# A change to a kernel

A Trainium2 kernel in raw Bass. Each change is traced through the code before it is run; then its result is given, and at the end why.

## The inputs

From the reference program:

~~~python
D_MODEL = 2048
BATCH = 1
SEQ = 256
DEPTH = 2
PLE_DIM = 256
N_BRANCH = 3
BRANCH_W = D_MODEL // 2
W_A = BRANCH_W
S5_GROUP = 16
S5_GROUPS = W_A // S5_GROUP
S5_STATE = 64
S5_DT_MIN = 0.001
S5_DT_MAX = 0.1
W_B = BRANCH_W
HY_ORDER = 2
HY_EMB = 33
HY_FF = 64
HY_DECAY_TARGET = 0.01
HY_FAST_DECAY = 0.3
HY_SLOW_DECAY = 1.5
MLA_HEADS = BRANCH_W // 128
MLA_NOPE = 128
MLA_ROPE = 64
MLA_V = 128
MLA_Q_LORA = D_MODEL // 4
MLA_KV_LORA = D_MODEL // 4
W_C = MLA_HEADS * MLA_V
ROPE_BASE = 10000.0
Q_BLOCK = 128
LN_EPS = 1e-5
RMS_EPS = 1e-6
DEEPNORM_ALPHA = (2 * DEPTH) ** 0.25
DEEPNORM_BETA = (8 * DEPTH) ** -0.25
SPLIT_SIZES = (W_A, W_A, 3 * W_B, W_B, MLA_Q_LORA, MLA_KV_LORA, MLA_ROPE, W_C,
               N_BRANCH * D_MODEL, D_MODEL)
N_IN = sum(SPLIT_SIZES)
kernel_name = "hybrid_s5_hyena_mla_deepnorm_encoder"
~~~

The reference program's inputs, by name, type and shape:

~~~text
x: float32 [1, 256, 2048]
p: float32 [2, 1, 256, 256]
positions: int32 [1, 256]
w_in: float32 [2, 2048, 16448]
s5_lambda_re: float32 [2, 2, 64, 64]
s5_lambda_im: float32 [2, 2, 64, 64]
s5_log_dt: float32 [2, 2, 64]
s5_b_re: float32 [2, 2, 64, 64, 16]
s5_b_im: float32 [2, 2, 64, 64, 16]
s5_c_re: float32 [2, 2, 64, 16, 64]
s5_c_im: float32 [2, 2, 64, 16, 64]
s5_d: float32 [2, 1024]
s5_w_glu: float32 [2, 1024, 1024]
s5_b_glu: float32 [2, 1024]
hy_conv_w: float32 [2, 3, 3072]
hy_conv_b: float32 [2, 3072]
hy_w1: float32 [2, 33, 64]
hy_b1: float32 [2, 64]
hy_w2: float32 [2, 64, 64]
hy_b2: float32 [2, 64]
hy_freq: float32 [2, 2, 64]
hy_w3: float32 [2, 64, 4096]
hy_b3: float32 [2, 4096]
hy_bias: float32 [2, 2, 1024]
mla_q_norm: float32 [2, 512]
mla_w_uq: float32 [2, 512, 1536]
mla_kv_norm: float32 [2, 512]
mla_w_ukv: float32 [2, 512, 2048]
w_lift: float32 [2, 3, 1024, 2048]
w_out: float32 [2, 2048, 2048]
w_ple: float32 [2, 256, 2048]
ln_g: float32 [2, 2048]
ln_b: float32 [2, 2048]
~~~

## The kernel

This version passes the check below. Parts that the changes do not touch are left out, as marked.

~~~python
import math
from contextlib import ExitStack
import numpy as np
import concourse.bass as bass
from concourse import mybir
F32 = mybir.dt.float32
F32R = mybir.dt.float32r
I32 = mybir.dt.int32
ALU = mybir.AluOpType
ACT = mybir.ActivationFunctionType
AX = mybir.AxisListType.X
P = 128
T = 256
D = 2048
DT = D // P
DEPTH = 2
W = 1024
WT = W // P
# ... lines 19 to 21 left out
DIRS = 2
PAIRS = 4
COLS = WT * DIRS * PAIRS
CHUNKS = 4
CW = 512
STEP = 4
HOPS = T // STEP
SEG = HOPS + 2
# ... lines 30 to 37 left out
SCALE = 192 ** -0.5
# ... lines 39 to 48 left out
B_AX = 0
B_S5 = B_AX + 8
# ... lines 51 to 61 left out
B_OUT = B_WPLE + 1
assert B_OUT + 16 == BLOCKS and all(b % 2 == 0 for b in (B_S5, B_LIFT0, B_LIFT, B_PLE, B_OUT0, B_OUT))
UNSPLIT = (11, 12, 14)
SPLITS = BLOCKS - UNSPLIT[2]
NEXT = BLOCKS
# ... lines 67 to 73 stand in the diff
    "hyc":  [4, 4, 6, 4, 18, 18, 18, 18],
    "lift": [4, 4, 4, 4, 0, 0, 0, 0],
    "ple":  [5, 5, 8, 8, 2, 2, 2, 2],
# ... lines 77 to 83 stand in the diff
def nth(layer, stage, bank, n):
    before = sum(FILLS[s][bank] for s in STAGES[:STAGES.index(stage)])
    return layer * PER_LAYER[bank] + (before + 1) + n
def read_out(layer, stage, bank, n):
    return nth(layer, stage, bank, n) + 1
def columns(*parts):
    at, out = 0, {}
# ... lines 91 to 94 left out
LP, LP_N = columns(("lam_re", COLS), ("lam_im", COLS), ("log_dt", COLS), ("d", WT), ("b_glu", WT),
                   ("conv_w0", 24), ("conv_w1", 24), ("conv_w2", 24), ("conv_b", 24), ("hy_bias", 16),
# ... lines 97 to 103 stand in the diff
    def did(self, ins):
        ins.then_inc(self.sem, 1)
        self.n += 1
    def wait(self, back=0):
        self.eng.wait_ge(self.sem, self.base + (self.n - back))
# ... lines 109 to 118 left out
def trunk(nc, x, blocks, lp, ln, bc, w1, w2, b3, decay, feats, pT, pos, angles, consts, out):
    with ExitStack() as ctx:
        def sb(name, cols, parts=P, dt=F32):
            return ctx.enter_context(nc.sbuf_tensor(name, [parts, cols], dt))
        def sem(name):
            return ctx.enter_context(nc.semaphore(name))
# ... lines 125 to 128 left out
        CON = sb("CON", CP_N)
        PAR = sb("PAR", LP_N)
        LNP = sb("LNP", 2 * DT)
        ANG = sb("ANG", 2)
# ... lines 133 to 139 stand in the diff
        def area(at, n):
            return ARENA[:, at * T:(at + n) * T]
# ... lines 142 to 145 left out
        def split(ap, n):
            return ap.rearrange("p (n w) -> p n w", n=n)
        def con(name):
            return CON[:, CP[name][0]:CP[name][1]]
# ... lines 150 to 158 left out
        ident, ones, half_pi, token4 = con("ident"), con("ones"), ANG[:, 1:2], con("token4")
# ... lines 160 to 164 left out
        U4 = area(73, 8)
# ... lines 166 to 176 stand in the diff
        LRAW, GRAW = area(65, 3)[:, 0:640], area(68, 3)[:, 0:640]
# ... lines 178 to 209 left out
        def tiles(buf, at, n, w=T):
            return buf[:, at:at + n * w].rearrange("p (n w) -> p n w", w=w)
        bank = [ctx.enter_context(nc.psum_tensor(f"bank{b}", [P, CW], F32)) for b in range(8)]
# ... lines 213 to 219 left out
        psum_free = [sem(f"psum_free{b}") for b in range(8)]
        x_loaded = [sem(f"x_loaded{i}") for i in range(GROUPS)]
        consts_loaded, pos_loaded, params_loaded, bc_loaded = sem("consts_loaded"), sem("pos_loaded"), sem("params_loaded"), sem("bc_loaded")
        setup_step, zeroed, b3_free = sem("setup_step"), sem("zeroed"), sem("b3_free")
        late_loaded = sem("late_loaded")
        b3_loaded, b3_cleared = sem("b3_loaded"), sem("b3_cleared")
        dec_loaded, dec_free = sem("dec_loaded"), sem("dec_free")
        dve_step, act_step = sem("dve_step"), sem("act_step")
        rope_arg, rope_ready = sem("rope_arg"), sem("rope_ready")
        half_angles, tanh_ready = sem("half_angles"), sem("tanh_ready")
# ... lines 230 to 236 stand in the diff
        gelu_ready, z_ready, glu_done = sem("gelu_ready"), sem("z_ready"), sem("glu_done")
# ... lines 238 to 246 left out
        var_ready, res_ready = sem("var_ready"), sem("res_ready")
# ... lines 248 to 253 stand in the diff
                return layer * (BLOCKS // 2) + (BLOCKS // 2 + 1)
            return layer * (BLOCKS // 2) + (block_ // 2 + 1) + turn * (per // 2)
        def split_number(layer, block_, turn=0, per=0):
# ... lines 257 to 271 left out
        def make_wh(act, half, layer, *which):
            act.wait_ge(w_loaded[slot(which[0], half)], load_number(layer, *which) * 16)
            for q in (2 * half, 2 * half + 1):
                act.wait_ge(parts_used[q], split_number(layer, *which))
                nc.scalar.activation(wh[q], raw(which[0], q), ACT.Copy).then_inc(wh_ready[q], 1)
# ... lines 277 to 287 left out
        def _(sp):
            flat = blocks.rearrange("l b h p n -> (l b h) p n")
# ... lines 290 to 295 left out
            with sp.Fori(1, DEPTH * HALVES // RING) as turn:
                for s in range(RING):
                    sp.wait_ge(w_used[s], turn * 2)
                    sp.dma_start(slots[s], flat[turn * RING + s]).then_inc(w_loaded[s], 16)
            for s in range(2):
                sp.wait_ge(w_used[s], DEPTH * HALVES // RING * 2)
                sp.dma_start(slots[s], flat[s]).then_inc(w_loaded[s], 16)
            for i in range(GROUPS):
                for b in (2 * i, 2 * i + 1):
                    sp.wait_ge(psum_free[b], read_out(DEPTH - 1, "out", b, 1))
# ... lines 306 to 308 left out
        def _(pool):
# ... lines 310 to 312 left out
            pool.dma_start(PAR[:], lp[0]).then_inc(params_loaded, 16)
            pool.wait_ge(x_loaded[GROUPS - 1], 16)
            pool.dma_start(CON[:], consts).then_inc(consts_loaded, 16)
            pool.sem_inc(y4_free, 1)
            with pool.Fori(0, DEPTH) as layer:
                pool.wait_ge(xh_ready, layer * GROUPS + GROUPS)
# ... lines 319 to 342 stand in the diff
                pool.dma_start(FE[0:33, :], feats).then_inc(late_loaded, 16)
                for c in range(CHUNKS):
                    if c:
                        pool.wait_ge(psum_free[7], read_out(layer, "hyc", 7, hyc((c - 1) // 2, "taps", (c - 1) % 2, 7)))
                    else:
                        pool.wait_ge(b3_cleared, layer + 1)
                    pool.sem_inc(b3_free, 1)
                    for d in range(2):
                        pool.dma_start(B3[64 * d:64 * d + 1, :], b3[layer, c, d:d + 1, :]).then_inc(b3_loaded, 16)
                    if c == 0:
                        pool.wait_ge(psum_full[5], nth(layer, "mla", 5, 8))
                    elif c == 2:
                        pool.wait_ge(psum_free[7], read_out(layer, "hyc", 7, hyc(0, "inv", 1, 7)))
                    pool.sem_inc(dec_free, 1)
# ... lines 357 to 359 left out
                pool.dma_start(PAR[:], lp[layer + 1]).then_inc(params_loaded, 16)
                pool.dma_start(PTI, pT[layer]).then_inc(late_loaded, 16)
                pool.wait_ge(late_loaded, layer * 64 + 64)
        def round_phase(dve, st, src, k, r, last=None):
# ... lines 364 to 375 left out
        def _(dve):
# ... lines 377 to 425 left out
            with dve.Fori(0, DEPTH) as layer:
# ... lines 427 to 505 left out
                for r in range(2):
                    for d in range(2):
                        for raw_, tab, n in ((LRAW, LE, 4), (GRAW, GT, 5)):
                            src = raw_[:, r * 5 * COLS:(r * 5 + n) * COLS].rearrange("p (k c d q) -> p d c q k", k=n, d=2, q=PAIRS)[:, d]
                            dst = tab.rearrange("p (c r d q k) -> p r d c q k", r=2, d=2, q=PAIRS, k=n)[:, r, d]
                            if (d == 0) == (n == 4):
                                src = src[:, :, :, ::-1]
# ... lines 513 to 517 left out
                v.memset(rts[:, 0:PAIRS, 0:1], 0.0)
                st.did(v.memset(rts[:, PAIRS:8, HOPS - 1:HOPS], 0.0))
# ... lines 520 to 526 stand in the diff
                with dve.Fori(0, WT) as ct:
                    st.enter(ct, DVE_S5_STEPS)
# ... lines 529 to 532 left out
                    wl_for = lambda j, q: make_wl_quarter(q, layer, B_S5 + j + 1, ct, 8)
# ... lines 534 to 546 left out
                    wl_for(0, 0)
                    st.did(v.tensor_tensor(terms(half(T2, 0), 4), br, l_i, ALU.mult))
# ... lines 549 to 569 stand in the diff
                    st.did(v.tensor_scalar(half(T2, 1), half(T2, 0), MAGIC, -MAGIC, ALU.add, ALU.add))
                    wl_for(1, 1)
                    add_block(0)
                    st.wait()
                    v.tensor_tensor(half(CS, 1), half(T2, 1), half(T2, 0), ALU.subtract).then_inc(frac_ready, 1)
                    st.did(v.tensor_tensor(terms(T1, 5), cr, g_r, ALU.mult))
                    dve.wait_ge(frac_ready, layer * WT + (ct + 1))
                    wl_for(1, 2)
# ... lines 578 to 625 stand in the diff
                    st.wait()
                    for d in range(2):
                        way = slice(None) if d == 0 else slice(None, None, -1)
                        seg = slice(d * T, (d + 1) * T)
# ... lines 630 to 642 left out
                    v.tensor_tensor(state(0), by_seg(half(V, 0)), by_seg(half(T2, 1)), ALU.subtract).then_inc(s_ready, 1)
                    wl_for(6, 2)
                    v.tensor_tensor(state(1), by_seg(half(T2, 0)), by_seg(half(V, 1)), ALU.add).then_inc(s_ready, 1)
                    wl_for(6, 3)
                    dve.wait_ge(s_ready, layer * (2 * WT) + (ct * 2 + 2))
                    wl_for(7, 0)
                    add_block(6)
                    for q in range(1, 4):
                        wl_for(7, q)
# ... lines 652 to 658 stand in the diff
                    free(v.tensor_scalar(rs, bank[4 + i][:, 0:T], 1 / 512, 1e-6, ALU.mult, ALU.add), 4 + i)
# ... lines 660 to 674 left out
                def rotate(x1, x2, n, o1, o2, t1, t2):
# ... lines 676 to 678 left out
                    st.did(v.tensor_tensor(o1, t1, t2, ALU.subtract)); st.wait()
# ... lines 680 to 984 left out
        def _(act):
# ... lines 986 to 992 left out
            for i in range(GROUPS):
                act.wait_ge(x_loaded[i], 16)
                a.activation(group(XH, i), group(RES, i), ACT.Copy).then_inc(xh_ready, 1)
            with act.Fori(0, DEPTH) as layer:
                st = Steps(act, act_step, layer, ACT_STEPS)
                full = lambda b, s, n: act.wait_ge(psum_full[b], nth(layer, s, b, n))
                out_of = lambda b, s, n: act.wait_ge(psum_free[b], read_out(layer, s, b, n))
                free = lambda ins, b: ins.then_inc(psum_free[b], 1)
# ... lines 1001 to 1004 left out
                a.activation(S[9], S[5], ACT.Tanh, scale=0.5).then_inc(tanh_ready, 1)
                a.activation(S[10], S[6], ACT.Sin, scale=0.5).then_inc(tanh_ready, 1)
                a.activation(S[11], S[8], ACT.Sin, bias=half_pi, scale=-0.5).then_inc(tanh_ready, 1)
                for m in range(WT):
# ... lines 1009 to 1012 left out
                    by_step = UP[m].rearrange("p (t c) -> p t c", t=STEP)
# ... lines 1014 to 1037 stand in the diff
                    split_high(0)
                    evict(0)
# ... lines 1040 to 1049 stand in the diff
                    st.did(a.activation(cos_, sin_, ACT.Abs))
                    a.activation(sin_, sin_, ACT.Sin, scale=-2 * PI_LOW)
# ... lines 1052 to 1054 left out
                    rts = RT.rearrange("p (n c) -> p n c", c=HOPS)
                    rate = lambda at: R4[:, bass.ds(ct * 8 + at, PAIRS)].unsqueeze(2).to_broadcast([P, PAIRS, HOPS - 1])
# ... lines 1057 to 1083 stand in the diff
                a.activation(SQ, PROJ[:, 24 * T:32 * T], ACT.Square).then_inc(sq_ready, 1)
                act.wait_ge(s_ready, layer * (2 * WT) + 2 * WT)
                for ct in range(WT):
                    act.wait_ge(y_loaded, layer * (128 * WT) + 128 * (ct + 1))
                    a.activation(Ut[:, ct, :].rearrange("p (c t) -> p c t", t=STEP),
                                 U4[:, ct * T:(ct + 1) * T].rearrange("p (t c) -> p c t", t=STEP), ACT.Gelu_apprx_tanh).then_inc(gelu_ready, 1)
# ... lines 1090 to 1230 left out
        def _(pe):
# ... lines 1232 to 1236 left out
            with pe.Fori(0, DEPTH) as layer:
                def take_bank(b, stage, n):
                    pe.wait_ge(psum_free[b], nth(layer, stage, b, n))
                def out_of(b, stage, n):
                    pe.wait_ge(psum_free[b], read_out(layer, stage, b, n))
                def done(ins, b):
                    ins.then_inc(psum_full[b], 1)
                pending = []
                def release(ins):
                    if pending:
                        ins.then_inc(*pending.pop(0))
# ... lines 1248 to 1305 left out
                def gated_block(stage, g, p, x, y, *which):
                    b = 0 if p < 4 else 2
                    if p in (0, 4):
                        for t in range(2):
                            take_bank(b + t, stage, lifted(stage, b + t, g))
                    token_block(b, y if b else x, p - 4 if b else p, 2 if b else 4, *which)
                def wide_half(b, half, *which):
                    for i in range(8):
                        q = half * 2 + i // 4
                        if i % 4 == 0:
                            pe.wait_ge(w_used[slot(which[0], half)], load_number(layer, *which) * 2 + (i // 4 - 1))
                            if which[0] == B_AX:
                                pe.wait_ge(xl_ready, layer * GROUPS + (q + 1))
                        h, l = (buf[q][:, i % 4 * P:(i % 4 + 1) * P] for buf in (wh, wl))
                        k = half * 8 + i
                        ins = mm(bank[b][:, :], h, xx[:, :, k, :], start=(k == 0), stop=(k == DT - 1), skip_group_check=True)
                        release(ins)
                        ins = mm(bank[b][:, 0:T], l, xh[:, k, :], start=False, stop=(k == DT - 1), skip_group_check=True)
                        if i == 3:
                            ins.then_inc(parts_used[q], 1)
                        elif i < 7:
                            release(ins)
                    pending.append((parts_used[q], 1))
                    return ins
                def wide_block(b, *which):
                    wide_half(b, 0, *which)
                    done(wide_half(b, 1, *which), b)
                for m in range(WT):
                    take_bank(m % 2, "ax", m // 2)
                    wide_block(m % 2, B_AX + m)
                settle()
# ... lines 1337 to 1419 stand in the diff
                    pe.wait_ge(sq_ready, layer + 1)
                    take_bank(4 + i, "mla", 0)
# ... lines 1422 to 1426 left out
                for k in range(WT):
                    w = unsplit(B_GLU + k // 2)
                    pe.wait_ge(gelu_ready, layer * WT + (k + 1))
                    for m in range(WT):
                        if k == 0 and m % 2 == 0:
                            take_bank(m // 2, "glu", 0)
                        at = (k % 2 * WT + m) * P
# ... lines 1434 to 1629 left out
                for g in range(GROUPS):
# ... lines 1631 to 1636 left out
                    for j in range(4) if g < 3 else range(3):
                        which = B_OUT + 4 * g + j if g or j else B_OUT0
                        for q in range(4):
                            part_made(q, which)
                            first = out_step(2 * g, 0, 4 * j + q, q)
# ... lines 1642 to 1660 left out
                for g in range(GROUPS):
                    for b in (2 * g, 2 * g + 1):
                        take_bank(b, "out", 1)
                    for m in range(4 * g, 4 * g + 4):
                        b = 2 * g + m // 2 % 2
                        for t in range(2):
                            at = (m % 2 * 2 + t) * P
# ... lines 1668 to 1670 left out
def block_of(tiles_):
    return np.concatenate(tiles_, axis=1)
def column_tiles(w, cols):
    return [w[k:k + P, cols] for k in range(0, w.shape[0], P)]
def weight_blocks(w_in, w_glu, w_uq, w_ukv, w3, w_lift, w_ple, w_out):
# ... lines 1676 to 1682 stand in the diff
    out += [block_of(column_tiles(w_in, np.tile(np.arange(32), 4) + c_kr + 32 * i)) for i in range(2)]
    out += [block_of(column_tiles(w_in, seg(z, m))) for z in (a_z, b_z, c_z) for m in range(WT)]
# ... lines 1685 to 1688 left out
    for half in range(2):
# ... lines 1690 to 1693 left out
    for half in range(2):
# ... lines 1695 to 1715 left out
def shape_constants():
    con = np.zeros((P, CP_N), np.float32)
    def put(name, a):
        con[:, CP[name][0]:CP[name][1]] = a
# ... lines 1720 to 1722 left out
    order = np.concatenate([np.arange(P), 255 - np.arange(P)])
# ... lines 1724 to 1727 left out
    put("isin", -np.sin(ang.T)[:P, by_parity] / T)
# ... lines 1729 to 1735 stand in the diff
    n_ch = 2 * W
# ... lines 1737 to 1744 left out
def kernel(x, p, positions, w_in, s5_lambda_re, s5_lambda_im, s5_log_dt, s5_b_re, s5_b_im, s5_c_re, s5_c_im,
# ... lines 1746 to 1760 left out
    con, angles, feats, decay = shape_constants()
# ... lines 1762 to 1772 left out
        ln.append(np.concatenate([feature_tiles(i[k][l]) for k in ("ln_g", "ln_b")], axis=1))
# ... lines 1774 to 1797 left out
~~~

## The check

Each version is built for the chip and then run in the instruction-level simulator with its race detector on. The run must end, and the outputs must be finite and agree with the reference within bounds. A version can fail by a data race, a semaphore race, a deadlock, NaN or inf, wrong values, a read of memory that it has not written, or a refusal by the build. The simulator fills memory that was never written with NaN and refuses most reads of bytes that still belong to an earlier tile.

## Change 1, to the kernel above

~~~diff
--- before.py
+++ after.py
@@ -67,7 +67,7 @@
 STAGES = ["ax", "s5", "glu", "mla", "lifta", "hyc", "lift", "ple", "out"]
 FILLS = {
     "ax":   [4, 4, 0, 0, 0, 0, 0, 0],
-    "s5":   [32, 32, 8, 8, 24, 16, 0, 8],
+    "s5":   [32, 32, 8, 8, 16, 16, 8, 8],
     "glu":  [1, 1, 1, 1, 0, 0, 0, 0],
     "mla":  [11, 11, 2, 2, 9, 9, 8, 8],
     "lifta": [4, 4, 4, 4, 0, 0, 0, 0],
@@ -77,7 +77,8 @@
     "out":  [2, 2, 2, 2, 2, 2, 2, 2],
 }
 ZIN = 24 + 2
-DVE_STEPS, DVE_S5_STEPS = 429, 22
+LAGS = 2 * STEP - 1
+DVE_STEPS, DVE_S5_STEPS = 421, 21
 SETUP_STEPS = 31
 ACT_STEPS, ACT_S5_STEPS = 8, 1
 PER_LAYER = [sum(FILLS[s][b] for s in STAGES) for b in range(8)]
@@ -97,7 +98,7 @@
                    ("q_norm", 4), ("kv_norm", 4),
                    ("b1", 1), ("b2", 1), ("freq0", 1), ("freq1", 1))
 CP, CP_N = columns(("cos", 2 * T), ("sin", 2 * T), ("icos", T), ("isin", T), ("token4", HOPS),
-                   ("ident", P), ("ones", P), ("eye4", 32))
+                   ("ident", P), ("ones", P), ("eye16", 16))
 class Steps:
     def __init__(self, eng, sem, layer, per_layer, first=0):
         self.eng, self.sem, self.base, self.n, self.per = eng, sem, layer * per_layer + first, 0, per_layer
@@ -133,7 +134,7 @@
         ROPE = sb("ROPE", 2 * T)
         NS = sb("NS", 16)[:]
         SM = sb("SM", 8)
-        sb("pad", 16)
+        sb("pad", 32)
         arena_at = nc.sbuf_base
         assert arena_at % 128 == 0, arena_at
         ARENA = nc.alloc_sbuf_tensor_at("ARENA", [P, 130 * T + T // 2], F32, offset=arena_at)
@@ -166,11 +167,12 @@
         T1, T2, V = area(65, 4), area(69, 4), area(81, 4)
         SP = area(85, 5)[:, 0:16 * SEG]
         TH, R4, RR = (area(85, 5)[:, 16 * SEG + i * COLS:16 * SEG + (i + 1) * COLS] for i in range(3))
-        E, ET, F, M = area(90, 8), area(98, 4), area(102, 10), area(112, 2)
+        E, EZ, ET, F, M = area(90, 4), area(94, 2), area(98, 4), area(102, 5), area(112, 1)
+        LAG = area(96, 1)[:, 0:LAGS * 16]
         CS, RT = area(116, 4), area(120, 2)
         LE, GT = area(122, 2), area(124, 3)[:, 0:COLS * 10]
         BK = ARENA[:, 126 * T + T // 2:130 * T + T // 2]
-        UC, DIAG = area(127, 1), area(85, 5)[:, 16 * SEG + 3 * COLS:16 * SEG + 3 * COLS + 32]
+        UC, DIAG = area(127, 1), area(85, 5)[:, 16 * SEG + 3 * COLS:16 * SEG + 3 * COLS + 16]
         Y4 = area(0, 1)
         UP = [(ET if m < 4 else BK)[:, m % 4 * T:(m % 4 + 1) * T] for m in range(WT)]
         SP0 = area(25, 3)
@@ -230,7 +232,8 @@
         us_written, us_landed, u4_loaded = sem("us_written"), sem("us_landed"), sem("u4_loaded")
         moved = sem("moved")
         e_ready, diag_ready = sem("e_ready"), sem("diag_ready")
-        uc_ready = sem("uc_ready")
+        uc_ready, ez_ready = sem("uc_ready"), sem("ez_ready")
+        lag_written, direct_done = sem("lag_written"), sem("direct_done")
         frac_ready, phase_ready = sem("frac_ready"), sem("phase_ready")
         f_ready, m_ready, s_ready = sem("f_ready"), sem("m_ready"), sem("s_ready")
         ys_written, y4_free, y_loaded = sem("ys_written"), sem("y4_free"), sem("y_loaded")
@@ -248,6 +251,7 @@
         stored = sem("stored")
         u_scratch = nc.dram_tensor("u_scratch", (DEPTH, WT, P, T), F32).ap()
         y_scratch = nc.dram_tensor("y_scratch", (WT, P, T), F32).ap()
+        lag_scratch = nc.dram_tensor("lag_scratch", (WT, P, LAGS * 16), F32).ap()
         block = ctx.enter_context(nc.Block())
         def load_number(layer, block_, turn=0, per=0):
             if block_ == NEXT:
@@ -319,24 +323,39 @@
                 pool.wait_ge(x_loaded[GROUPS - 1], 16)
                 pool.dma_start(LNP[:], ln[layer]).then_inc(bc_loaded, 16)
                 pool.dma_start(area(49, 16), bc[layer]).then_inc(bc_loaded, 16)
+                def load_input(m):
+                    pool.wait_ge(us_written, layer * (16 * WT) + 16 * (m + 1))
+                    pool.sem_inc(us_landed, 1)
+                    by_step = u_scratch[layer, m].rearrange("(s n h) (t c) -> s t h n c", s=2, n=4, t=STEP)
+                    for s_ in range(2):
+                        for t in range(STEP):
+                            rows = slice(64 * s_ + 16 * t, 64 * s_ + 16 * t + 16)
+                            pool.dma_start(split(U4[rows, m * T:(m + 1) * T], 4), by_step[s_, t]).then_inc(u4_loaded, 16)
                 for m in range(WT):
                     pool.wait_ge(psum_free[m % 2], read_out(layer, "ax", m % 2, m // 2))
                     pool.dma_start(u_scratch[layer, m], UP[m]).then_inc(us_written, 16)
-                    pool.wait_ge(us_written, layer * (16 * WT) + 16 * (m + 1))
-                    pool.sem_inc(us_landed, 1)
-                    by_step = u_scratch[layer, m].rearrange("(q g) (t c) -> t g q c", q=PAIRS, t=STEP)
-                    for t in range(STEP):
-                        pool.dma_start(split(U4[32 * t:32 * t + 32, m * T:(m + 1) * T], PAIRS), by_step[t]).then_inc(u4_loaded, 16)
+                    if m:
+                        load_input(m - 1)
+                load_input(WT - 1)
                 with pool.Fori(0, WT) as ct:
-                    pool.wait_ge(psum_free[7], read_out(layer, "s5", 7, ct))
+                    pool.wait_ge(psum_free[4], read_out(layer, "s5", 4, ct * 2 + 1))
+                    pool.dma_start(lag_scratch[ct], LAG).then_inc(lag_written, 16)
+                    pool.wait_ge(lag_written, layer * (16 * WT) + (ct * 16 + 16))
+                    by_half = lag_scratch[ct].rearrange("(s n h) x -> s h n x", s=2, n=4)
+                    for s_ in range(2):
+                        for t in range(STEP):
+                            rows = slice(64 * s_ + 16 * t, 64 * s_ + 16 * t + 16)
+                            pool.dma_start(split(M[rows, :], 4), by_half[s_][:, :, (STEP - 1 - t) * 16:(2 * STEP - 1 - t) * 16]).then_inc(m_ready, 16)
+                    for b in (6, 7):
+                        pool.wait_ge(psum_free[b], read_out(layer, "s5", b, ct))
                     pool.dma_start(y_scratch[ct], Y4).then_inc(ys_written, 16)
                     pool.wait_ge(ys_written, layer * (16 * WT) + (ct * 16 + 16))
                     pool.sem_inc(y4_free, 1)
-                    by_group = y_scratch[ct].rearrange("(g t h) (q c) -> q g h t c", g=2, t=STEP, q=PAIRS)
+                    by_group = y_scratch[ct].rearrange("(s t h) (q g c) -> q s g h t c", s=2, t=STEP, q=2, g=2)
                     for q in range(PAIRS):
                         for g_ in range(2):
                             rows = slice(32 * q + 16 * g_, 32 * q + 16 * g_ + 16)
-                            pool.dma_start(split(U4[rows, bass.ds(ct * T, T)], STEP), by_group[q, g_]).then_inc(y_loaded, 16)
+                            pool.dma_start(split(U4[rows, bass.ds(ct * T, T)], STEP), by_group[q // 2, q % 2, g_]).then_inc(y_loaded, 16)
                 pool.wait_ge(yl_ready, layer * 4 + 1)
                 pool.dma_start(W1[0:33, :], w1[layer]).then_inc(late_loaded, 16)
                 pool.dma_start(W2[0:64, :], w2[layer]).then_inc(late_loaded, 16)
@@ -520,7 +539,6 @@
                 st.wait()
                 add_input(6)
                 make_wl(dve, v, layer, B_AX + 8)
-                dve.wait_ge(zeroed, layer * 4 + 4)
                 dve.wait_ge(consts_loaded, 16)
                 dve.wait_ge(bc_loaded, layer * 32 + 32)
                 add_input(7)
@@ -549,21 +567,16 @@
                     wl_for(0, 1)
                     st.did(v.tensor_tensor(terms(half(T2, 1), 4), bi, l_r, ALU.mult))
                     wl_for(0, 2)
-                    rows = [slice(64 * g, 64 * g + 64) for g in range(2)]
-                    own = lambda buf, r, g: buf.rearrange("p (r n g h) -> p r n g h", r=2, g=2, h=16)[rows[g], r, :, g, :]
-                    flat = lambda buf, g: buf[rows[g], :].rearrange("p (n h) -> p n h", h=16)
-                    dve.wait_ge(psum_free[4], nth(layer, "s5", 4, ct * 3))
-                    v.tensor_tensor(DIAG, con("eye4"), PAR[:, bass.ds(ct + LP["d"][0], 1)].to_broadcast([P, 32]), ALU.mult).then_inc(diag_ready, 1)
+                    dve.wait_ge(psum_free[4], nth(layer, "s5", 4, ct * 2))
+                    v.tensor_tensor(DIAG, con("eye16"), PAR[:, bass.ds(ct + LP["d"][0], 1)].to_broadcast([P, 16]), ALU.mult).then_inc(diag_ready, 1)
                     st.wait(2)
-                    for g in range(2):
-                        v.tensor_tensor(own(E, 0, g), flat(half(T1, 0), g), flat(half(T1, 1), g), ALU.subtract).then_inc(e_ready, 1)
+                    v.tensor_tensor(half(E, 0), half(T1, 0), half(T1, 1), ALU.subtract).then_inc(e_ready, 1)
                     st.wait()
-                    for g in range(2):
-                        v.tensor_tensor(own(E, 1, g), flat(half(T2, 0), g), flat(half(T2, 1), g), ALU.add).then_inc(e_ready, 1)
+                    v.tensor_tensor(half(E, 1), half(T2, 0), half(T2, 1), ALU.add).then_inc(e_ready, 1)
                     wl_for(0, 3)
                     turns = TH[:, bass.ds(ct * 8, 8)].unsqueeze(2).to_broadcast([P, 8, HOPS])
                     hops = token4.unsqueeze(1).to_broadcast([P, 8, HOPS])
-                    dve.wait_ge(e_ready, layer * (4 * WT) + (ct * 4 + 4))
+                    dve.wait_ge(e_ready, layer * (2 * WT) + (ct * 2 + 2))
                     wl_for(1, 0)
                     st.did(v.tensor_tensor(half(T2, 0).rearrange("p (n c) -> p n c", n=8), turns, hops, ALU.mult))
                     st.wait()
@@ -578,48 +591,52 @@
                     st.did(v.tensor_tensor(terms(T2, 5), ci, g_i, ALU.mult))
                     wl_for(1, 3)
                     ft = [b[:, 0:40 * 16] for b in (T1, T2)]
-                    own_f = lambda r, g: F.rearrange("p (r n g c) -> p r n g c", r=2, g=2, c=80)[rows[g], r, :, g, :]
-                    flat_f = lambda buf, g: buf[rows[g], :].rearrange("p (n c) -> p n c", c=80)
-                    dve.wait_ge(psum_free[7], nth(layer, "s5", 7, ct))
-                    for g in range(2):
-                        st.wait(g)
-                        st.did(v.tensor_tensor(own_f(0, g), flat_f(ft[0], g), flat_f(ft[1], g), ALU.subtract))
-                        if g:
-                            st.wait()
-                        wl_for(2, g)
+                    for b in (6, 7):
+                        dve.wait_ge(psum_free[b], nth(layer, "s5", b, ct))
+                    st.wait()
+                    st.did(v.tensor_tensor(F[:, 0:40 * 16], ft[0], ft[1], ALU.subtract))
+                    wl_for(2, 0)
+                    st.wait()
+                    wl_for(2, 1)
                     st.did(v.tensor_tensor(terms(T1, 5), cr, g_i, ALU.mult))
                     wl_for(2, 2)
                     add_block(1)
                     st.did(v.tensor_tensor(terms(T2, 5), ci, g_r, ALU.mult))
                     wl_for(2, 3)
                     st.wait()
-                    for g in range(2):
-                        v.scalar_tensor_tensor(out=own_f(1, g), in0=flat_f(ft[0], g), scalar=-1.0, in1=flat_f(ft[1], g),
-                                               op0=ALU.mult, op1=ALU.subtract).then_inc(f_ready, 1)
-                        wl_for(3, g)
+                    v.scalar_tensor_tensor(out=F[:, 40 * 16:80 * 16], in0=ft[0], scalar=-1.0, in1=ft[1],
+                                           op0=ALU.mult, op1=ALU.subtract).then_inc(f_ready, 1)
+                    wl_for(3, 0)
+                    wl_for(3, 1)
                     wl_for(3, 2)
                     add_block(2)
                     wl_for(3, 3)
                     cos_, sin_ = half(CS, 0), half(CS, 1)
                     dve.wait_ge(phase_ready, layer * WT + (ct + 1))
-                    dve.wait_ge(f_ready, layer * (2 * WT) + (ct * 2 + 2))
+                    dve.wait_ge(f_ready, layer * WT + (ct + 1))
+                    of_class = lambda b, s_: b.rearrange("p (m s c) -> p s m c", s=2, c=HOPS)[:, s_].unsqueeze(1).to_broadcast([P, 2, 4, HOPS])
+                    by_part = lambda b: b.rearrange("p (r m c) -> p r m c", r=2, c=HOPS)
+                    def rotated(buf, wave, s_):
+                        return v.tensor_tensor(by_part(half(buf, s_)), of_class(wave, s_), by_part(bank[2 + s_][:, :]), ALU.mult)
                     full(2, "s5", ct)
-                    st.did(v.tensor_tensor(half(T1, 0), cos_, bank[2][:, :], ALU.mult))
+                    st.did(rotated(T1, cos_, 0))
                     wl_for(4, 0)
-                    free(v.tensor_tensor(half(T1, 1), sin_, bank[2][:, :], ALU.mult), 2)
+                    free(rotated(T2, sin_, 0), 2)
                     wl_for(4, 1)
                     add_block(3)
                     full(3, "s5", ct)
-                    st.did(v.tensor_tensor(half(T2, 0), cos_, bank[3][:, :], ALU.mult))
+                    st.did(rotated(T1, cos_, 1))
                     wl_for(4, 2)
-                    free(v.tensor_tensor(half(T2, 1), sin_, bank[3][:, :], ALU.mult), 3)
+                    free(rotated(T2, sin_, 1), 3)
                     wl_for(4, 3)
-                    out_of(3, "s5", ct)
+                    for b in (2, 3):
+                        out_of(b, "s5", ct)
+                    in_order = lambda b: b.rearrange("p (m s c) -> p s m c", s=2, c=HOPS)
+                    of_part = lambda b, r: b.rearrange("p (s r m c) -> p r s m c", s=2, r=2, c=HOPS)[:, r]
                     st.wait()
-                    st.did(v.tensor_tensor(half(V, 0), half(T1, 0), half(T2, 1), ALU.add))
+                    st.did(v.tensor_tensor(in_order(half(V, 0)), of_part(T1, 0), of_part(T2, 1), ALU.add))
                     wl_for(5, 0)
-                    out_of(2, "s5", ct)
-                    st.did(v.tensor_tensor(half(V, 1), half(T2, 0), half(T1, 1), ALU.subtract))
+                    st.did(v.tensor_tensor(in_order(half(V, 1)), of_part(T1, 1), of_part(T2, 0), ALU.subtract))
                     wl_for(5, 1)
                     add_block(4)
                     two = lambda b: b.rearrange("p (r c) -> p r c", r=2)
@@ -652,7 +669,8 @@
                     add_block(7)
                     st.wait()
                     st.leave(WT)
-                out_of(7, "s5", WT - 1)
+                for b in (6, 7):
+                    out_of(b, "s5", WT - 1)
                 for i in range(2):
                     rs = RS[:, i * T:(i + 1) * T]
                     full(4 + i, "mla", 0)
@@ -1014,24 +1032,21 @@
                     a.activation(by_step, bank[m % 2][:, T:2 * T].rearrange("p (c t) -> p t c", t=STEP), ACT.Copy).then_inc(moved, 1)
                     if m == 1:
                         act.wait_ge(consts_loaded, 16)
-                    if 1 <= m < 5:
-                        clear = (E[:, 0:4 * T], E[:, 4 * T:8 * T], F[:, 0:5 * T], F[:, 5 * T:10 * T])[m - 1]
-                        a.activation(clear, CON[:, 0:clear.shape[1]], ACT.Copy, scale=0.0).then_inc(zeroed, 1)
+                        a.activation(EZ, CON[:, 0:2 * T], ACT.Copy, scale=0.0).then_inc(zeroed, 1)
                 act.wait_ge(tanh_ready, layer * 3 + 3)
                 with act.Fori(0, WT) as ct:
                     st.enter(ct, ACT_S5_STEPS)
                     def evict(j):
                         full(j % 2, "s5", ct * 4 + j // 2)
                         a.activation(PROJ[:, bass.ds(ct * (8 * T) + j * T, T)], bank[j % 2][:, T:2 * T], ACT.Copy).then_inc(moved, 1)
-                    def turned(q):
-                        b = 4 + q % 2
-                        full(b, "s5", ct * (3, 2)[q % 2] + q // 2)
-                        free(a.activation(ET[:, q % 2 * CW:(q % 2 + 1) * CW], bank[b][:, :], ACT.Copy), b)
-                    def window(q, t):
-                        rows = slice(32 * t, 32 * t + 32)
-                        src = bank[4][32 * q:32 * q + 32, (3 - t) * 32:(7 - t) * 32]
-                        by_group = lambda b, order: b.rearrange(order, t=STEP, g=2)
-                        return a.activation(by_group(M[rows, q * P:(q + 1) * P], "p (g t h) -> p t g h"), by_group(src, "p (t g h) -> p t g h"), ACT.Copy)
+                    def turned(g):
+                        full(4 + g, "s5", ct * 2)
+                        free(a.activation(ET[:, g * CW:(g + 1) * CW], bank[4 + g][:, :], ACT.Copy), 4 + g)
+                    def first_step(g, d):
+                        rows, k = slice(64 * g, 64 * g + 64), (STEP - 1) * (1 - d)
+                        into = EZ[rows, :].rearrange("p (r d q g h) -> p r d q g h", r=2, d=2, q=PAIRS, g=2)[:, :, d, :, g, :]
+                        of = E[rows, :].rearrange("p (r d q k h) -> p r d q k h", r=2, d=2, q=PAIRS, k=STEP)[:, :, d, :, k, :]
+                        return a.activation(into, of, ACT.Copy)
                     def split_high(j):
                         for half in range(2):
                             make_wh(act, half, layer, B_S5 + j + 1, ct, 8)
@@ -1040,10 +1055,14 @@
                     split_high(1)
                     evict(1)
                     act.wait_ge(us_landed, layer * WT + WT)
-                    act.wait_ge(u4_loaded, layer * (64 * WT) + (ct * 64 + 64))
+                    act.wait_ge(u4_loaded, layer * (128 * WT) + (ct * 128 + 128))
                     a.activation(UC, U4[:, bass.ds(ct * T, T)], ACT.Copy).then_inc(uc_ready, 1)
                     turned(0)
                     turned(1)
+                    act.wait_ge(zeroed, layer + 1)
+                    for g in range(2):
+                        for d in range(2):
+                            first_step(g, d).then_inc(ez_ready, 1)
                     make_wh(act, 0, layer, B_S5 + 3, ct, 8)
                     act.wait_ge(frac_ready, layer * WT + (ct + 1))
                     cos_, sin_ = CS[:, 0:CW], CS[:, CW:2 * CW]
@@ -1057,27 +1076,23 @@
                     a.activation(rts[:, 0:PAIRS, 1:HOPS], rate(0), ACT.Copy)
                     a.activation(rts[:, PAIRS:8, 0:HOPS - 1], rate(PAIRS), ACT.Copy).then_inc(phase_ready, 1)
                     evict(2)
-                    turned(2)
-                    turned(3)
                     split_high(3)
                     evict(3)
+                    full(4, "s5", ct * 2 + 1)
+                    free(a.activation(LAG, bank[4][:, 0:LAGS * 16], ACT.Copy), 4)
                     split_high(4)
                     evict(4)
                     split_high(5)
                     evict(5)
-                    full(4, "s5", ct * 3 + 2)
-                    for q in range(PAIRS):
-                        for t in range(STEP):
-                            ins = window(q, t)
-                        if q < 2:
-                            make_wh(act, q, layer, B_S5 + 7, ct, 8)
-                    free(ins, 4)
+                    split_high(6)
                     evict(6)
                     split_high(7)
                     evict(7)
                     act.wait_ge(y4_free, layer * WT + (ct + 1))
-                    full(7, "s5", ct)
-                    free(a.activation(Y4, bank[7][:, 0:T], ACT.Copy), 7)
+                    for g in range(2):
+                        full(7 - g, "s5", ct)
+                        into = Y4.rearrange("p (q g c) -> p q g c", q=2, g=2)[:, :, g, :]
+                        free(a.activation(into, split(bank[7 - g][:, 0:P], 2), ACT.Copy), 7 - g)
                     st.leave(WT)
                 for b in (0, 1):
                     out_of(b, "s5", 31)
@@ -1337,83 +1352,95 @@
                 pe.wait_ge(consts_loaded, 16)
                 with pe.Fori(0, WT) as ct:
                     part_of = lambda buf, r, d, q, w: buf[:, (r * 8 + d * PAIRS + q) * w:(r * 8 + d * PAIRS + q + 1) * w]
-                    uc = lambda q: UC[:, q * HOPS:(q + 1) * HOPS]
+                    uc = lambda q, g: UC[:, (q // 2 * 2 + g) * HOPS:(q // 2 * 2 + g + 1) * HOPS]
+                    halves = [slice(64 * g, 64 * g + 64) for g in range(2)]
                     def block_at(j):
                         take_bank(j % 2, "s5", ct * 4 + j // 2)
                         wide_block(j % 2, B_S5 + j, ct, 8)
-                    def turn(q):
-                        b = 4 + q % 2
-                        if q == 0:
-                            pe.wait_ge(e_ready, layer * (4 * WT) + (ct * 4 + 4))
-                        take_bank(b, "s5", ct * (3, 2)[q % 2] + q // 2)
-                        for i in range(4):
-                            ins = nc.tensor.transpose(bank[b][:, i * P:(i + 1) * P], part_of(E, i % 2, i // 2, q, P), ident)
-                            if i < 3:
-                                release(ins)
-                        done(ins, b)
-                    def inputs(q):
-                        if q == 0:
-                            pe.wait_ge(uc_ready, layer * WT + (ct + 1))
-                            take_bank(2, "s5", ct)
-                            take_bank(3, "s5", ct)
-                        out_of(4 + q % 2, "s5", ct * (3, 2)[q % 2] + q // 2)
-                        for i in range(4):
-                            d, r = i // 2, i % 2
+                    def turn():
+                        pe.wait_ge(e_ready, layer * (2 * WT) + (ct * 2 + 2))
+                        for g in range(2):
+                            take_bank(4 + g, "s5", ct * 2)
+                        for i in range(8):
                             for g in range(2):
-                                o = bank[2 + r][64 * g:64 * g + 64, (d * PAIRS + q) * HOPS:(d * PAIRS + q + 1) * HOPS]
-                                at = q % 2 * CW + i * P + 64 * g
-                                ins = mm(o, ET[:, at:at + 64], uc(q), start=True, stop=True)
-                                if q == PAIRS - 1 and d == g == 1:
-                                    done(ins, 2 + r)
+                                ins = nc.tensor.transpose(bank[4 + g][:, i * 64:(i + 1) * 64], E[halves[g], i * P:(i + 1) * P], ident[halves[g], halves[g]])
+                                if i == 7:
+                                    done(ins, 4 + g)
                                 else:
                                     release(ins)
+                    def inputs():
+                        pe.wait_ge(uc_ready, layer * WT + (ct + 1))
+                        for b in (2, 3):
+                            take_bank(b, "s5", ct)
+                        for b in (4, 5):
+                            out_of(b, "s5", ct * 2)
+                        for i in range(8):
+                            for s_ in range(2):
+                                for g in range(2):
+                                    o = bank[2 + s_][halves[g], i * HOPS:(i + 1) * HOPS]
+                                    ins = mm(o, ET[halves[s_], g * CW + i * 64:g * CW + (i + 1) * 64], uc(i % 2 * 2 + s_, g)[halves[s_], :], start=True, stop=True)
+                                    if i == 7 and g == 1:
+                                        done(ins, 2 + s_)
+                                    else:
+                                        release(ins)
                     def lags():
-                        pe.wait_ge(f_ready, layer * (2 * WT) + (ct * 2 + 2))
-                        take_bank(4, "s5", ct * 3 + 2)
+                        pe.wait_ge(f_ready, layer * WT + (ct + 1))
+                        pe.wait_ge(ez_ready, layer * (4 * WT) + (ct * 4 + 4))
+                        take_bank(4, "s5", ct * 2 + 1)
+                        at_quarter = lambda q: slice(64 * (q % 2) + 32 * (q // 2), 64 * (q % 2) + 32 * (q // 2) + 32)
                         for d in range(2):
-                            at, first = (1 - d) * 96, (STEP - 1) * (1 - d) * 32
+                            at = (1 - d) * (STEP - 1) * 16
                             for r in range(2):
                                 for q in range(PAIRS):
-                                    w_ = part_of(E, r, d, q, P)[:, first:first + 32]
-                                    f = part_of(F, r, d, q, 160).rearrange("p (g k h) -> p k g h", g=2, h=16)[:, d:d + STEP]
-                                    release(mm(bank[4][32 * q:32 * q + 32, at:at + P], w_, f, start=(d == r == 0), stop=False, skip_group_check=True))
+                                    f = part_of(F, r, d, q, 80)[:, d * 16:d * 16 + 64]
+                                    release(mm(bank[4][at_quarter(q), at:at + 64], part_of(EZ, r, d, q, 32), f, start=(d == r == 0), stop=False, skip_group_check=True))
                         pe.wait_ge(diag_ready, layer * WT + (ct + 1))
+                        at = (STEP - 1) * 16
                         for q in range(PAIRS):
-                            ins = mm(bank[4][32 * q:32 * q + 32, 96:P], ident[:, 32 * q:32 * q + 32], DIAG, start=False, stop=True, skip_group_check=True)
+                            ins = mm(bank[4][at_quarter(q), at:at + 16], ident[:, 32 * q:32 * q + 32], DIAG, start=False, stop=True, skip_group_check=True)
                         done(ins, 4)
+                    def direct():
+                        pe.wait_ge(m_ready, layer * (128 * WT) + (ct * 128 + 128))
+                        for b in (6, 7):
+                            take_bank(b, "s5", ct)
+                        for q in range(2):
+                            for g in range(2):
+                                for s_ in range(2):
+                                    at = slice((q * 2 + g) * 64, (q * 2 + g + 1) * 64)
+                                    ins = mm(bank[7 - g][halves[s_], q * HOPS:(q + 1) * HOPS], M[halves[s_], at], uc(q * 2, g)[halves[s_], :],
+                                             start=(q == 0), stop=False, skip_group_check=True)
+                                    if q == g == 1:
+                                        ins.then_inc(direct_done, 1)
+                                    else:
+                                        release(ins)
                     def outputs():
                         pe.wait_ge(s_ready, layer * (2 * WT) + (ct * 2 + 2))
-                        out_of(4, "s5", ct * 3 + 2)
-                        take_bank(7, "s5", ct)
-                        for q in range(PAIRS):
-                            o = [bank[7][64 * g:64 * g + 64, q * HOPS:(q + 1) * HOPS] for g in range(2)]
-                            for g in range(2):
-                                release(mm(o[g], M[:, q * P + 64 * g:q * P + 64 * g + 64], uc(q), start=True, stop=False))
+                        pe.wait_ge(direct_done, layer * (2 * WT) + (ct * 2 + 2))
+                        for q in range(2):
                             for d in range(2):
                                 for r in range(2):
-                                    f = lambda g: part_of(F, r, d, q, 160)[:, g * 80 + (1 - d) * 16:g * 80 + (1 - d) * 16 + 64]
-                                    x_ = part_of(SP, r, d, q, SEG)[:, 2 * d:2 * d + HOPS]
-                                    for g in range(2):
-                                        ins = mm(o[g], f(g), x_, start=False, stop=(d == 1 and r == 1))
-                        done(ins, 7)
+                                    for s_ in range(2):
+                                        for g in range(2):
+                                            f = part_of(F, r, d, 2 * q + s_, 80)[halves[g], (1 - d) * 16:(1 - d) * 16 + 64]
+                                            x_ = part_of(SP, r, d, 2 * q + s_, SEG)[halves[g], 2 * d:2 * d + HOPS]
+                                            ins = mm(bank[7 - g][halves[s_], q * HOPS:(q + 1) * HOPS], f, x_, start=False, stop=(d == 1 and r == 1), skip_group_check=True)
+                                            if q == d == r == s_ == 1:
+                                                done(ins, 7 - g)
+                                            else:
+                                                release(ins)
                     for b in (0, 1):
                         out_of(b, "ax", 3)
                     block_at(0)
                     block_at(1)
-                    turn(0)
-                    turn(1)
+                    turn()
                     block_at(2)
-                    inputs(0)
-                    inputs(1)
-                    turn(2)
-                    turn(3)
+                    inputs()
                     block_at(3)
-                    inputs(2)
-                    inputs(3)
+                    lags()
                     block_at(4)
-                    lags()
                     block_at(5)
                     block_at(6)
+                    direct()
                     block_at(7)
                     outputs()
                 for i in range(2):
@@ -1676,7 +1703,8 @@
     seg = lambda at, m: slice(at + m * P, at + (m + 1) * P)
     a_x, a_z, b_u, b_z, c_q, c_kv, c_kr, c_z, gates, ple = np.cumsum(
         [0, W, W, 3 * W, W, 512, 512, 64, W, 3 * D])
-    out = [block_of(column_tiles(w_in, seg(a_x, m))) for m in range(WT)]
+    by_class = np.arange(P).reshape(2, 2, 32).transpose(1, 0, 2).reshape(-1)
+    out = [block_of(column_tiles(w_in, a_x + m * P + by_class)) for m in range(WT)]
     out += [block_of(column_tiles(w_in, seg(b_u, m))) for m in range(24)]
     out += [block_of(column_tiles(w_in, seg(c_q, m))) for m in range(4)]
     out += [block_of(column_tiles(w_in, seg(c_kv, m))) for m in range(4)]
@@ -1729,7 +1757,7 @@
     put("token4", STEP * np.arange(HOPS))
     put("ident", np.eye(P))
     put("ones", 1.0)
-    put("eye4", np.tile(np.eye(32), (PAIRS, 1)))
+    put("eye16", np.tile(np.eye(16), (2 * PAIRS, 1)))
     half = 32
     inv = np.float32(10000.0) ** (-np.arange(half, dtype=np.float32) / np.float32(half))
     angles = np.stack([np.tile(inv, 4), np.full(P, HALF_PI, np.float32)], axis=1).astype(np.float32)
~~~

### Trace

1. The diff, hunk by hunk.
 - `FILLS["s5"]`: bank 4 goes 24→16, bank 6 goes 0→8, bank 5 stays 16.
 - `LAGS` = 7; `DVE_STEPS` 429→421, `DVE_S5_STEPS` 22→21.
 - Constants: `eye4` (32 columns) becomes `eye16` (16); `pad` goes 16→32.
 - Arena: E 4 units, new EZ, LAG in unit 96, F 5 units, M 1 unit, DIAG 16 columns.
 - Semaphores `ez_ready`, `lag_written`, `direct_done`; DRAM `lag_scratch`.
 - Pool: `load_input` lags one tile behind the `u_scratch` store; 8 loads per tile; M is filled by DMA through `lag_scratch`; Y4 waits for banks 6 and 7.
 - DVE: `zeroed` wait dropped; E and F written densely; rotation reordered; end waits on banks 6 and 7.
 - ACT: EZ cleared once per layer, `turned` per half, `first_step`, LAG eviction, Y4 from banks 7 and 6.
 - PE: `turn`, `inputs`, `lags`, `direct`, `outputs` rewritten.
 - Host: `by_class` column order, `eye16` values.

2. Space and shapes. E is r2·d2·q4·k4·h16 = 1024 = 4·256 columns. EZ is 2·2·4·2·16 = 512 = 2·256. F is 2·8·80 = 1280 = 5·256. M is 4·64 = 256. LAG is 112 of unit 96. DIAG starts at 16·66+192 = 1248 and ends at 1264, under 1280. CON loses 16 columns and `pad` gains 16, so `arena_at` does not move. Units 90–93, 94–95, 96, 98–101, 102–106 and 112 are disjoint.

3. DVE step counts. The F part 0 loop did two `st.did`; the new code has one. That is 22−1 = 21 per trip, and 8 trips give 429−8 = 421. Both constants agree.

4. Pool input loads. The sequence is store 0, store 1, then `load_input(0)` waiting `us_written >= 16`. Could store 1's increments meet that wait? Stores 0 and 1 are both outstanding, each adding 16 to one semaphore. The Trainium skill's DMA page states that when two DMAs in flight share a semaphore, a wait for the first's count can pass before it has fully landed. On the chip this is a real weakness. The wait also precedes the read of `u_scratch[layer, 0]`, so a partial landing would expose stale DRAM. However, the preceding version also has ACT waiting on `u4_loaded >= ct * 64 + 64` while loads for later tiles may be in flight. So cumulative counts over overlapping Pool DMAs exist in code that passes. This does not make the new wait sound; it makes its detection uncertain. It stands as a possible semaphore race.

5. PE operands. `turn` transposes `E[halves[g], ...]`, 64×128, with `ident[halves[g], halves[g]]`; output is 128×64, and eight make 512 columns, one bank. In `inputs`, row half `s_` goes to bank `2 + s_`, so the two row tiles use different banks. In `lags`, lhsT has 32 columns and each q writes its own quadrant: starts 0, 64, 32, 96. `start` at d=r=0 clears each quadrant once. The d=0 columns are 48–111, the d=1 columns 0–63, and columns 0–47 then have clear bits and are overwritten. All legal.

6. `direct` against `outputs`. `direct` sends row tile `s_` to partitions `halves[s_]` of bank `7 - g`; `outputs` sends row tile g to both halves of bank `7 - g`. Could different row tiles collide in one bank × quadrant? The last two `direct` matmuls increment `direct_done`, 2 per trip, and `outputs` waits for `ct * 2 + 2`. The Trainium skill says matmuls complete in program order, so earlier ones are done too. That wait closes it.

7. Bank 4 counts, layer 0. Bank 4 has no `ax` fill, so `nth(0,"s5",4,n)` = 1+n. Trip 0: `turn` takes n=0 (free ≥ 1), `turned(0)` frees to 2; `lags` takes n=1 (≥ 2), the LAG copy frees to 3. Trip 1: `turn` takes n=2 (≥ 3), which is met. Trip 7 ends at free 17, the 16 fills declared. Pool's `read_out(..., 4, ct * 2 + 1)` is 3 on trip 0. Consistent.

8. Bank 5 counts, layer 0. Again `nth(0,"s5",5,n)` = 1+n. `turn` does `take_bank(4 + g, "s5", ct * 2)` for g=0 and 1, so bank 5 is taken at n = 0, 2, 4, …, 14. Who fills and frees bank 5?
 - PE: `done(ins, 4 + g)` at i=7, once per trip. `lags` writes bank 4 only, `inputs` 2 and 3, `direct` and `outputs` 6 and 7, `block_at` 0 and 1.
 - ACT: `free(..., 4 + g)` in `turned(1)`, once per trip. The removed `turned(3)` gave the second free.

 Trip 0: free starts at 1, `take_bank` needs 1; full goes to 1; `turned(1)` waits full ≥ 1 and frees to 2; `inputs` waits `read_out` = 2 and passes. Trip 1: `take_bank(5, "s5", 2)` needs free ≥ 3, but the value is 2.

9. Could something else raise `psum_free[5]` before trip 1? Previously bank 5 was filled at `ct * 2 + q // 2` for q=1 and 3: exactly two per trip, 16 in all, equal to `FILLS`. Bank 4's old 24 was likewise two turns plus lags. So the unseen, unchanged lines of the loop contribute no extra free in that accounting, and the next uses of bank 5 are in `mla`, after the loop on PE. PE blocks inside `turn` at ct=1 after `block_at(1)`. ACT's `turned(0)` then cannot pass: it needs a full count of bank 4 that PE never issues, since both `take_bank` calls come before the transposes. DVE and Pool wait behind them. This is a permanent stop.

10. Remaining places. EZ: `zeroed` ≥ layer+1 precedes `first_step`, and `ez_ready` (4 per trip) precedes `lags`; each trip rewrites the same blocks and the zeros stay. M: 8 DMAs add 128 per trip, and `direct` waits ct·128+128. Y4: `y4_free` guards both copies. No further fault in these.

11. Weighing. The bank 5 wait for 3 with only 2 available is independent of timing and arrives on the second trip of the first layer. The `us_written` overlap is earlier but depends on how DMA completions are treated, and similar overlapping counts occur in the passing version. The forecast is a hang, with a semaphore race as the second possibility.

Verdict before the run: it deadlocks (chance of passing: 3 in 100).

### Result

The version failed with a semaphore race.

~~~text
SemaphoreRace: Pool (I-177) waits for semaphore $158 us_written >= 16, which can be met by Pool (I-165) (incremented it to 16) and also by Pool (I-171) (incremented it to 32): on hardware the wait may pass after either.
~~~

## Trying a fix

Step 4 found it: `us_written >= 16` in `load_input(0)` (I-177) counts store I-165, yet I-171 is already outstanding. `load_input(m - 1)` can precede store m; parity semaphores would leave `u4_loaded` unordered. Steps 8 and 9 found the bank 5 slip: one fill per trip, 8 per layer.

~~~diff
--- before.py
+++ after.py
@@ -68,5 +68,5 @@
 FILLS = {
     "ax":   [4, 4, 0, 0, 0, 0, 0, 0],
-    "s5":   [32, 32, 8, 8, 16, 16, 8, 8],
+    "s5":   [32, 32, 8, 8, 16, 8, 8, 8],
     "glu":  [1, 1, 1, 1, 0, 0, 0, 0],
     "mla":  [11, 11, 2, 2, 9, 9, 8, 8],
@@ -334,7 +334,7 @@
                 for m in range(WT):
                     pool.wait_ge(psum_free[m % 2], read_out(layer, "ax", m % 2, m // 2))
-                    pool.dma_start(u_scratch[layer, m], UP[m]).then_inc(us_written, 16)
                     if m:
                         load_input(m - 1)
+                    pool.dma_start(u_scratch[layer, m], UP[m]).then_inc(us_written, 16)
                 load_input(WT - 1)
                 with pool.Fori(0, WT) as ct:
@@ -1041,5 +1041,5 @@
                         a.activation(PROJ[:, bass.ds(ct * (8 * T) + j * T, T)], bank[j % 2][:, T:2 * T], ACT.Copy).then_inc(moved, 1)
                     def turned(g):
-                        full(4 + g, "s5", ct * 2)
+                        full(4 + g, "s5", ct * (2 - g))
                         free(a.activation(ET[:, g * CW:(g + 1) * CW], bank[4 + g][:, :], ACT.Copy), 4 + g)
                     def first_step(g, d):
@@ -1361,5 +1361,5 @@
                         pe.wait_ge(e_ready, layer * (2 * WT) + (ct * 2 + 2))
                         for g in range(2):
-                            take_bank(4 + g, "s5", ct * 2)
+                            take_bank(4 + g, "s5", ct * (2 - g))
                         for i in range(8):
                             for g in range(2):
@@ -1374,5 +1374,5 @@
                             take_bank(b, "s5", ct)
                         for b in (4, 5):
-                            out_of(b, "s5", ct * 2)
+                            out_of(b, "s5", ct * (6 - b))
                         for i in range(8):
                             for s_ in range(2):
~~~

Each `us_written` wait now precedes the next store. Store m follows `load_input(m - 1)`, so its completion also orders those loads before the next ones, as in the passing kernel. Bank 5 takes n = ct and ends at 8 fills, which `mla` then counts from. The risk is a left-out line that relies on 16 fills of bank 5, or another fault in the rewritten arithmetic; neither shows in print, so a pass is more likely than not. Chance of passing: 70 in 100.

The patched version passed the check.

The pass confirms the two parts together; the bank 5 hunks had no run of their own, and nothing was run on a chip. Moving the store cures the overlap on `us_written` but gives up part of the lag: store m now waits until `load_input(m - 1)` has issued its loads. "would leave `u4_loaded` unordered" does not hold: `us_landed` would cover all but the last two tiles' loads, and `y4_free`, which follows Pool's awaited `lag_scratch` store, would cover those before ACT waits for them.

## Why change 1 failed

The deciding rule is on the Trainium skill's DMA page: the 16 of a DMA is up to sixteen separate +1s from engines that finish independently, so when two DMAs in flight share a semaphore, a threshold that counts only the first does not show which has landed. Before the change the wait directly followed its own store, and no later store was outstanding.

By that page a chip may be harmed: the loads could read `u_scratch[layer, 0]` before it has all landed. This was not run on a chip.

The second fault was found by arithmetic and never shown by a run. A bank's take and read counts must advance by the fills made per trip. Bank 5 gets one, so its index is `ct` and its entry in `FILLS` is 8; bank 4 gets two.

The trace in hindsight. Step 4 had the right pair and the right rule, then discounted them because overlapping counts "exist in code that passes". The analogy with `u4_loaded` does not hold. In the kernel before the change, a store was issued and awaited between one tile's loads and the next. Each engine's semaphore write lands only after its earlier writes, so the awaited store also showed that the earlier loads had landed. What step 4 needed was that removed order.

Step 11 repeated the analogy and ranked a second-trip stop above an overlap it called earlier, against an explicit skill rule.

Steps 8 and 9 found a second fault, which the run did not reach. The patched version carries its repair: `FILLS` says 8 for bank 5, and `full` and `take_bank` use `ct * (2 - g)`, `out_of` uses `ct * (6 - b)`.

To carry over. When a change issues a second DMA before the wait for the first, check whether both increment the semaphore of that wait; a cumulative threshold that counts only the first does not tell which of the two has landed, unless something else orders the second's increments after the first's.
